# A change to a kernel

A Trainium2 kernel in raw Bass. Each change is traced through the code before it is run; then its result is given, and at the end why.

## The inputs

From the reference program:

~~~python
D_MODEL = 1024
BATCH = 1
SEQ = 256
DEPTH = 1
MEM_LEN = 256
D_MIX = D_MODEL
D_RWKV = D_MIX // 2
D_CONV = D_MIX - D_RWKV
RWKV_HEAD = 64
RWKV_HEADS = D_RWKV // RWKV_HEAD
CONV_WIDTH = 31
DECAY_LORA = 64
AAA_LORA = 64
MV_LORA = 32
GATE_LORA = 128
XA_HEADS = 4
XA_HEAD_DIM = D_MODEL // XA_HEADS
D_FF = -(-8 * D_MODEL // (3 * 256)) * 256
RMS_EPS = 1e-6
LN_EPS = 1e-5
GN_EPS = 64e-5
DECAY_SCALE = math.exp(-0.5)
N_RWKV_COLS = 3 * D_RWKV + DECAY_LORA + AAA_LORA + GATE_LORA
N_IN_FIRST = 2 * D_CONV + N_RWKV_COLS
N_IN_REST = N_IN_FIRST + MV_LORA
DEPTH_2 = 2
N_MIXERS = 2
N_A_LAYERS = (DEPTH_2 + N_MIXERS - 1) // N_MIXERS
N_B_LAYERS = DEPTH_2 // N_MIXERS
ATTN_HEAD_DIM = 128
ATTN_HEADS = D_MODEL // ATTN_HEAD_DIM
MOBA_BLOCK = 256
MOBA_TOPK = 3
Q_CHUNK = 128
ROPE_THETA = 10000.0
SSM_EXPAND = 2
SSM_D_INNER = SSM_EXPAND * D_MODEL
SSM_HEAD_DIM = 64
SSM_HEADS = SSM_D_INNER // SSM_HEAD_DIM
SSM_GROUPS = 8
SSM_HEADS_PER_GROUP = SSM_HEADS // SSM_GROUPS
def setup_inputs(seed=0):
    out = dict(first_inputs(seed))
    for name, value in second_inputs(seed + 1).items():
        if name != "x":
            out[name + "_2"] = value
    return out
def setup_inputs(seed=0):
    import zlib
    import numpy as np
    out = dict(_drawn_inputs(seed))
    spreads = {}
    factors = {'conv_ln_b': 3.551,
     'k_k': 7.281,
     'lnx_b': 4.956,
     'ffn1_norm_2': 3.38,
     'ffn2_norm_2': 3.835,
     'attn_q_norm_2': 8.0,
     'attn_k_norm_2': 8.0,
     'ssm_conv_b_2': 4.496,
     'ssm_norm_2': 8.103}
    for name, (base, spread) in spreads.items():
        noise = np.random.default_rng([zlib.crc32(name.encode()), seed]).standard_normal(out[name].shape)
        drawn = base * np.exp(spread * noise) if base else spread * noise
        out[name] = __import__('jax').numpy.asarray(drawn.astype(out[name].dtype))
    for name, factor in factors.items():
        out[name] = (out[name] * factor).astype(out[name].dtype)
    return out
~~~

## The kernel

This version passes the check below. Parts that the changes do not touch are left out, as marked.

~~~python
import math
from collections import namedtuple
from contextlib import ExitStack
import concourse.bass as bass
from concourse import mybir
F32 = mybir.dt.float32
F32R = mybir.dt.float32r
I32 = mybir.dt.int32
ALU = mybir.AluOpType
ACT = mybir.ActivationFunctionType
AX = mybir.AxisListType
P = 128
T = 256
TT = T // P
D = 1024
# ... lines 16 to 18 left out
HD = 64
# ... lines 20 to 25 left out
DECAY = math.exp(-0.5)
# ... lines 27 to 35 left out
PCOLS = [("gain", 80), ("ssm_norm", 16), ("mu", 14), ("w0", 4), ("a0", 4), ("k_k", 4), ("k_a", 4), ("r_k", 4),
         ("lnx_g", 4), ("lnx_b", 4), ("conv_w", 124), ("conv_b", 4), ("ln_g", 4), ("ln_b", 4),
         ("sconv_w", 128), ("sconv_b", 32), ("wa_up", 512), ("g_up", 512), ("w_dt", 256)]
# ... lines 39 to 45 stand in the diff
        out[name] = (at, width)
        at += width
    return out, at
# ... lines 49 to 51 left out
def build_program(nc, W, cols, rows, post_gains, consts, x_in, mem_in, pos_in, out):
    with ExitStack() as ctx:
# ... lines 54 to 65 left out
        xn_t = sb("x_normed", TT * D)
# ... lines 67 to 74 left out
        pos_i = sb("pos_i", TT, I32)
        ARENA = 20500
        arena = sb("arena", ARENA)
# ... lines 78 to 81 left out
        PS = ctx.enter_context(nc.psum_tensor("PS", [P, 8, 512], F32))
        def pc(name, i=0, n=1):
            at = PAT[name][0] + i
            return ptab[:, at:at + n]
# ... lines 86 to 88 left out
        def cn(name, i=0, n=None):
            at, w = CAT[name]
            n = w if n is None else n
            return ctab[:, at + i:at + i + n]
        ident = cn("ident")
        used_small = [0]
        def sm(n):
            used_small[0] += n
            assert used_small[0] <= 1400
# ... lines 98 to 111 stand in the diff
        r_f, k_f, v_f = Q_r[:, 0:1024], Q_r[:, 1024:2048], Q_r[:, 2048:3072]
        conv = region(o, 1024); o += 1024
        usig = conv
        MEM = region(o, 2048).rearrange("p (t d) -> p t d", t=TT)
        glu = region(o, 1024); o += 1024
        decay = region(o, 1024); o += 1024
        a_f = region(o, 1024); o += 1024
        g_f = region(o, 1024); o += 1024
        kk = region(o, 1024); o += 1024
        V_t = region(o, 1024).rearrange("p (t d) -> p t d", t=TT); o += 1024
# ... lines 122 to 128 stand in the diff
        Loff, Qi = sg_t[:, 0:512], sg_t[:, 512:1024]
        two = lambda ap: ap.rearrange("p (t d) -> p t d", t=TT)
        A_t = two(region(o, 1024)); o += 1024
        RU0, U0, XA = two(v_f), two(decay), two(sg_t[:])
        GT = a_f.rearrange("p (g c d) -> p g c d", g=2, c=4)
        RT = pin_r[:, 1024:2048]
# ... lines 135 to 141 stand in the diff
        Loffs, Qis = (Loff, a_f[:, 0:512]), (Qi, a_f[:, 512:1024])
        YF_r = xn_t[:]
        YF = YF_r.rearrange("p (c t) -> p c t", c=KC)
# ... lines 145 to 173 left out
        posf, trig, turns = sm(TT), sm(256), sm(256)
        nmax, psum_, rsum = sm(8), sm(8), sm(8)
        qkms, qkstd, qkr = sm(32), sm(32), sm(32)
        dta_r, dt_, dte, aexp = sm(64), sm(64), sm(64), sm(32)
        dta = dta_r.rearrange("p (t h) -> p t h", t=TT)
        nacs, dec0, eacs = sm(64), sm(32), sm(32)
        cvar, cstd, crstd, bst, bag = sm(2), sm(2), sm(2), sm(12), sm(4)
        ymean, ynvar, ynstd, ynrstd = sm(16), sm(16), sm(16), sm(16)
        ysms, ysstd, ysr = sm(16), sm(16), sm(16)
        NAMES = ("half_done hi_ready lo_ready hT_hi g_mult g_hi_ready yf_ready yf_hi o_hi o_ready ysT_hi "
# ... lines 184 to 198 stand in the diff
        loaded = [sem(f"loaded{r}") for r in range(R)]
        def done(eng, name, slot, i=0):
# ... lines 201 to 207 left out
        def _(pool):
            tt = nc.gpsimd.tensor_tensor
            c16 = lambda ap: ap.rearrange("p (s t) -> p s t", s=16)
            for k in range(3):
                if k:
                    pool.wait_ge(S.gain_read, k)
                else:
# ... lines 215 to 234 stand in the diff
                    tt(glu, glu, usig, ALU.mult).then_inc(S.glu_ready, 1)
                    pool.wait_ge(S.conv_ready, 1)
# ... lines 237 to 243 stand in the diff
                pool.wait_ge(S.qk_normed, q + 1)
                if q:
                    pool.wait_ge(S.qk_roped, q)
                for t in range(TT):
                    sin = tr[:, 0, t, :].unsqueeze(1).broadcast_to([P, 8, 64])
                    tt(w2[:, t, :, 0:64], s4[:, t, :, 64:128], sin, ALU.mult)
                    last = tt(w2[:, t, :, 64:128], s4[:, t, :, 0:64], sin, ALU.mult)
                last.then_inc(S.sin_ready, 1)
            pool.wait_ge(S.rows_loaded, 16)
            pool.wait_ge(S.sT_ready, 10)
            pool.wait_ge(S.decay2_done, 2)
            r4 = lambda ap: ap.rearrange("p (r d) -> p r d", r=4)
            b4 = lambda ap: ap.unsqueeze(2).broadcast_to([P, 4, 64])
            def gate(n):
# ... lines 258 to 260 left out
                tt(y, y, z_s[:, t, g * 256:(g + 1) * 256], ALU.mult).then_inc(S.g_yev, 1)
# ... lines 262 to 301 left out
        def _(pe):
            mm = nc.tensor.matmul
# ... lines 304 to 434 left out
            pe.wait_ge(S.consts_loaded, 16)
            norm(0)
# ... lines 437 to 443 stand in the diff
                    for q, rows_ in enumerate((slice(0, 64), slice(64, 128))):
                        for c in range(4):
                            at = PAT["wa_up"][0] + c * P
                            last = mm(PS[:, 4 + 2 * q + c // 2, c % 2 * T:(c % 2 + 1) * T], ptab[rows_, at:at + P],
                                      Q[rows_, 12, :], start=True, stop=True)
                    last.then_inc(S.wa_done, 1)
                if n == 4:
                    pe.wait_ge(S.a_ready, 1)
                    for c in range(4):
                        last = mm(PS[:, 6 + c // 2, c % 2 * T:(c % 2 + 1) * T], pc("g_up", c * P, P), Q[:, 13, :],
# ... lines 454 to 464 stand in the diff
            pe.wait_ge(S.pin_ready, 11)
            pe.wait_ge(S.ab_ready, 1)
            pe.wait_ge(S.rk_ready, 2)
            pe.wait_ge(S.g_ready, 1)
            banks = [0, 1, 2, 3, 6, 7]
            for q, src in enumerate((v_f, k_f, a_f)):
                for t in range(TT):
                    for c in range(4):
                        last = nc.tensor.transpose(PS[:, banks[2 * q + t], c * P:(c + 1) * P],
# ... lines 474 to 479 stand in the diff
                                               ident)
            last.then_inc(S.at_done, 1)
# ... lines 482 to 485 left out
            def gram(bank, lhs, rhs, t, at=0):
                for h, ch, c, hp, cp, tok in chunks(t):
                    last = mm(PS[cp:cp + 64, bank + h % 2, at + c * 64:at + (c + 1) * 64],
# ... lines 489 to 506 left out
            for lv in range(5):
# ... lines 508 to 510 left out
                if lv == 0:
                    pe.wait_ge(S.at_ready, 2)
                    for t in range(TT):
                        blockmul(6 + t, MTs[t], V_t[:, t, :], t).then_inc(S.ru_done, 1)
# ... lines 515 to 776 left out
        def _(act):
# ... lines 778 to 793 left out
            def stats(k, src=X, parts=0):
# ... lines 795 to 808 left out
                A(xn[:, 1, 512:1024], src[:, 1, 512:1024], ACT.Square, accum_out=ssq[:, 2:3]).then_inc(S.ssq_own, 1)
                act.wait_ge(S.ssq_own, 2 * k + 2)
                act.wait_ge(S.ms_ready, k + 1)
                A(std[:, 1:2], ssq[:, 2:3], ACT.Sqrt, bias=ms[:, 1:2], scale=1.0 / D).then_inc(S.std_ready, 1)
            def to_h(k):
                for c in range(KC):
                    act.wait_ge(S.xT_ready, 4 * k + c // 2 + 1)
# ... lines 816 to 822 left out
            def ysquare(k, bank, name, slot):
# ... lines 824 to 827 left out
                A(ystd[:, 0:1], yssq[:, 0:1], ACT.Sqrt, bias=eps, scale=1.0 / D).then_inc(S.ystd_ready, 1)
                act.wait_ge(S.y_half, k + 1)
# ... lines 830 to 834 left out
                A(ystd[:, 1:2], yssq[:, 2:3], ACT.Sqrt, bias=yms[:, 1:2], scale=1.0 / D).then_inc(S.ystd_ready, 1)
            def ffn(f):
                def silu(b, i=0, ii=0):
# ... lines 838 to 844 left out
                    act.wait_ge(S.g_mult, ii * 2 + (NB * f + b + 1))
                    A(g_hi[:, b % 2, :, :].rearrange("p j t -> p (j t)"), sg[:, b % 2, :], ACT.Copy)\
# ... lines 847 to 852 stand in the diff
                cursor[0] += LOOP * ((NB - 3) // 2 - 1)
                silu(NB - 1)
# ... lines 855 to 857 left out
            def attention(a, scale, causal):
                def exps(h):
                    act.wait_ge(S.nmax_ready, 4 * a + h + 1)
                    for t in range(TT):
                        keys, s = (P if causal and t == 0 else T), 2 * h + t
                        last = A(prob[:, s, 0:keys], PS[:, h, t * T:t * T + keys], ACT.Exp, bias=nmax[:, s:s + 1],
                                 scale=scale, accum_out=psum_[:, s:s + 1])
# ... lines 865 to 875 left out
            act.dma_start(ctab[:], consts).then_inc(S.consts_loaded, 16)
            act.dma_start(ptab[:], cols).then_inc(S.params_loaded, 16)
            act.dma_start(rtab[:], rows.broadcast_to([P, NR_])).then_inc(S.rows_loaded, 16)
            act.dma_start(pos_i[:], pos_in).then_inc(S.pos_loaded, 16)
# ... lines 880 to 885 left out
            split(3)
            act.wait_ge(S.pad_ready, 1)
# ... lines 888 to 897 stand in the diff
                    A(usig[:, (n - 9) * 512:(n - 8) * 512], PS[:, n % 4, :], ACT.Sigmoid).then_inc(S.pin_ready, 1)
                if n == 0:
                    act.wait_ge(S.q_mixed, 1)
                    A(Q[0:64, 12, :], Q[0:64, 12, :], ACT.Tanh).then_inc(S.lora_ready, 1)
                    A(Q[:, 13, :], Q[:, 13, :], ACT.Sigmoid).then_inc(S.lora_ready, 2)
                if n == 2:
                    act.wait_ge(S.q_mixed, 3)
                    for c in range(4):
                        last = A(kk[:, c * T:(c + 1) * T], Q[:, 4 + c, :], ACT.Copy, scale=pc("k_k", c))
                    last.then_inc(S.kkraw_ready, 1)
                    act.wait_ge(S.wa_done, 1)
                    for c in range(4):
                        A(decay[:, c * T:(c + 1) * T], PS[:, 4 + c // 2, c % 2 * T:(c % 2 + 1) * T], ACT.Sigmoid,
                          bias=pc("w0", c))
                    for c in range(4):
                        last = A(a_f[:, c * T:(c + 1) * T], PS[:, 6 + c // 2, c % 2 * T:(c % 2 + 1) * T], ACT.Sigmoid,
# ... lines 914 to 939 stand in the diff
                    A(Qis[t], PS[:, 3 * t, :], ACT.Copy).then_inc(S.invq_ready, 1)
                if lv == 0:
                    for t in range(TT):
                        act.wait_ge(S.ru_done, t + 1)
                        A(RU0[:, t, :], PS[:, 6 + t, :], ACT.Copy).then_inc(S.ru_ready, 1)
            for t in range(TT):
                act.wait_ge(S.u_done, t + 1)
                A(U0[:, t, :], PS[:, t, :], ACT.Copy).then_inc(S.u_ready, 1)
            for g in range(NCK):
# ... lines 949 to 964 stand in the diff
                act.wait_ge(S.yT_ready, n + 1)
                A(h_hi[:, cs, :], YF[:, cs, :], ACT.Copy).then_inc(S.yf_hi, 1)
# ... lines 967 to 975 left out
            for n in range(4):
                when_done("km", n)
                A(kmT[:, 2 * n:2 * n + 2, :], PS[:, 4 + n % 2, :].rearrange("p (c t) -> p c t", c=2), ACT.Copy)\
                    .then_inc(S.kmT_ready, 1)
# ... lines 980 to 982 left out
            for b in range(4):
                A(vm[:, b // 2, b % 2 * 512:(b % 2 + 1) * 512], PS[:, b, :], ACT.Copy).then_inc(S.vm_ready, 1)
# ... lines 985 to 990 left out
            def outputs(a, first, banks):
                for n in range(banks):
                    act.wait_ge(S.o_done, [0, 4, 6][a] + n + 1)
                    A(h_hi[:, first + 2 * n:first + 2 * n + 2, :], PS[:, n, :].rearrange("p (c t) -> p c t", c=2),
                      ACT.Copy).then_inc(S.o_hi, 1)
# ... lines 996 to 1043 left out
            def conv_silu(c):
                act.wait_ge(S.conv4_ready, c + 1)
                dst = (xsT if c < 16 else bcT)[:, c % 16, :]
                A(dst, ctmp[:, c // 2 % 4, c % 2 * T:(c % 2 + 1) * T], ACT.Silu).then_inc(S.xbc_ready, 1)
            for n in range(16):
# ... lines 1049 to 1051 left out
                for j in range(2):
                    c = 2 * n + j
                    A(ctmp[:, n % 4, j * T:(j + 1) * T], PS[:, 4 + n % 4, j * T:(j + 1) * T], ACT.Identity,
                      bias=pc("sconv_b", c), scale=pc("sconv_w", 3 * 32 + c)).then_inc(S.conv1_ready, 1)
# ... lines 1056 to 1063 left out
            for n in range(10):
                act.wait_ge(S.sT_done, n + 1)
                if n < 8:
                    dst = xtok[:, n // 4, n % 4 * 512:(n % 4 + 1) * 512]
                else:
                    dst = Btok[:, (n - 8) * 4:(n - 7) * 4, :].rearrange("p g n -> p (g n)")
# ... lines 1070 to 1077 left out
            for n in range(2 * G):
# ... lines 1079 to 1082 left out
                for r in range(4):
                    h = 4 * g + r
                    last = A(LT[:, b, r, :], PS[:, b, r * P:(r + 1) * P], ACT.Exp,
                             bias=nacs[:, t * 32 + h:t * 32 + h + 1])
# ... lines 1087 to 1100 left out
            for c in range(16):
# ... lines 1102 to 1105 left out
                A(h_hi[:, c % KC, :], PS[:, c // 2 % 4, c % 2 * T:(c % 2 + 1) * T], ACT.Copy,
                  scale=pc("ssm_norm", c)).then_inc(S.ysT_hi, 1)
# ... lines 1108 to 1112 left out
        def _(dve):
            v = nc.vector
            steps = [0]
            def step(ins):
                steps[0] += 1
                ins.then_inc(S.dve_step, 1)
                dve.wait_ge(S.dve_step, steps[0])
# ... lines 1120 to 1151 left out
            def ynorm(k, bank):
# ... lines 1153 to 1161 left out
                v.tensor_scalar(yms[:, 1:2], yssq[:, 1:2], 1.0 / D, 1e-6, ALU.mult, ALU.add).then_inc(S.yms_ready, 1)
# ... lines 1163 to 1171 left out
            def residual(bank, factor, name, slot):
# ... lines 1173 to 1177 left out
                v.scalar_tensor_tensor(X[:, 0, :], PS[:, bank:bank + 2, :].rearrange("p a b -> p (a b)"), factor, X[:, 0, :],
                                       ALU.mult, ALU.add).then_inc(S.x_part, 2)
                for h in range(2):
                    if h:
                        done(dve, name, slot)
                    else:
                        dve.wait_ge(S.y_half, first_of_n + 1)
# ... lines 1185 to 1190 stand in the diff
                    split(n + 6, i)
                    dve.wait_ge(S.half_done, LOOP * i + n + 4)
                    dve.wait_ge(S.silu_ready, ii * 2 + (NB * f + b + 1))
# ... lines 1194 to 1197 left out
                    v.tensor_tensor(g_lo[:, b % 2, :, :].rearrange("p j t -> p (j t)"), sg[:, b % 2, :],
                                    g_hi[:, b % 2, :, :].rearrange("p j t -> p (j t)").bitcast(F32),
# ... lines 1200 to 1205 stand in the diff
                cursor[0] += LOOP * ((NB - 3) // 2 - 1)
                hidden(NB - 1)
            def attention(a, scale, causal):
# ... lines 1209 to 1246 left out
            to_h(0)
            split(3)
# ... lines 1249 to 1262 stand in the diff
                split(min(cursor[0], 21))
# ... lines 1264 to 1336 stand in the diff
            def tap_steps(n):
                if len(taps) == 124:
                    dve.wait_ge(S.glu_ready, 1)
                for _ in range(min(n, len(taps))):
                    back, c = taps.pop(0)
                    cs = slice(c * T, (c + 1) * T)
                    weight = pc("conv_w", (30 - back) * 4 + c)
                    if back == 0:
                        last_ = v.tensor_scalar(conv[:, cs], glu[:, cs], weight, pc("conv_b", c), ALU.mult, ALU.add)
# ... lines 1346 to 1351 left out
                    elif not taps:
                        last_.then_inc(S.conv_ready, 1)
            for t in range(TT):
# ... lines 1355 to 1360 left out
                v.tensor_tensor(heads(XiT), grams(0, 256), m24(cn("off1T")), ALU.mult)
                v.tensor_tensor(heads(MT), grams(2, 0), m24(cn("s_lt_t")), ALU.mult)
                v.tensor_tensor(heads(RKT), grams(2, 256), m24(cn("s_le_t")), ALU.mult)
                v.tensor_tensor(heads(RBT), grams(6, 0), m24(cn("s_le_t")), ALU.mult).then_inc(S.gram_ready, 1)
                dve.wait_ge(S.gram_ready, t + 1)
                v.tensor_tensor(h8(XiT), h8(XiT), b8(cn("eye64")), ALU.add)
                step(v.tensor_tensor(h8(Xi), h8(NL), b8(cn("off", 0, 64)), ALU.mult))
                v.tensor_tensor(h8(Xi), h8(Xi), b8(cn("eye64")), ALU.add)
                v.tensor_tensor(h8(Loff), h8(NL), b8(cn("off", 64, 64)), ALU.mult).then_inc(S.inv_ready, 1)
# ... lines 1370 to 1377 left out
                        last = v.tensor_tensor(h8(Loff), h8(NL), b8(cn("off", (lv + 2) * 64, 64)), ALU.mult)
# ... lines 1379 to 1390 left out
            def carry(g, bank):
                dve.wait_ge(S.gt_done, g)
                v.tensor_tensor(GT[:, g - 1, :, :], PS[:, bank, :].rearrange("p (c d) -> p c d", c=4),
                                cn("pair").unsqueeze(1).broadcast_to([P, 4, P]), ALU.mult).then_inc(S.gt_ready, 1)
            for t in range(TT):
                dve.wait_ge(S.xa_done, t + 1)
                v.tensor_copy(XA[:, t, :], PS[:, 2 + t, :]).then_inc(S.xa_ready, 1)
# ... lines 1398 to 1400 left out
            dve.wait_ge(S.rt_done, 1)
            for t in range(TT):
                for ch in range(2):
                    part = slice(ch * 64, (ch + 1) * 64)
# ... lines 1405 to 1408 left out
                last.then_inc(S.rt_ready, 1)
# ... lines 1410 to 1415 left out
            def head_stats(t):
                ts, sq = slice(8 * t, 8 * t + 8), sqr[:, t * 512:(t + 1) * 512].rearrange("p (h d) -> p h d", h=8)
                dve.wait_ge(S.yc_ready, 2 * t + 2)
                step(v.tensor_reduce(ymean[:, ts], y8(t), AX.X, ALU.add))
                step(v.tensor_scalar(ymean[:, ts], ymean[:, ts], 1.0 / 64, None, ALU.mult))
                step(v.tensor_tensor(y8(t), y8(t), b8h(ymean, t), ALU.subtract))
                step(v.tensor_tensor(sq, y8(t), y8(t), ALU.mult))
                step(v.tensor_reduce(ynvar[:, ts], sq, AX.X, ALU.add))
            head_stats(0)
            dve.wait_ge(S.convT_done, 1)
            for t in range(TT):
                last = v.bn_stats(bst[:, 6 * t:6 * t + 6], PS[:, 4 + t, :])
            step(last)
# ... lines 1429 to 1436 stand in the diff
                                crstd[:, t:t + 1], ALU.subtract, ALU.mult).then_inc(S.cn_ready, 1)
            def yf_low(n):
                cs = [slice(0, 4), slice(4, 6), slice(6, 8)][n]
                dve.wait_ge(S.yf_hi, n + 1)
# ... lines 1441 to 1449 stand in the diff
            split(2 * FIRST["w_out"] + 5)
            for n in range(2):
                dve.wait_ge(S.ynT_done, n + 1)
                for c in (2 * n, 2 * n + 1):
                    last = v.scalar_tensor_tensor(YF[:, 4 + c, :], PS[:, 4 + n, c % 2 * T:(c % 2 + 1) * T], pc("lnx_g", c),
                                                  bonus[:, c * T:(c + 1) * T], ALU.mult, ALU.add)
                step(last)
                yt = YF[:, 4 + 2 * n:6 + 2 * n, :].rearrange("p c t -> p (c t)")
                v.tensor_tensor(yt, yt, g_f[:, n * 512:(n + 1) * 512], ALU.mult).then_inc(S.yT_ready, 1)
                dve.wait_ge(S.yT_ready, n + 1)
# ... lines 1460 to 1471 left out
            def outputs(a, first, banks):
                for n in range(banks):
                    dve.wait_ge(S.o_hi, [0, 4, 6][a] + n + 1)
                    cs = slice(first + 2 * n, first + 2 * n + 2)
                    v.tensor_tensor(h_lo[:, cs, :], PS[:, n, :].rearrange("p (c t) -> p c t", c=2),
                                    h_hi[:, cs, :].bitcast(F32), ALU.subtract).then_inc(S.o_ready, 1)
# ... lines 1478 to 1491 left out
            for q in range(2):
                when_done("qk"[q], 3)
                dve.wait_ge(S.qk_sq, q + 1)
                qs = slice(q * 16, (q + 1) * 16)
                step(v.tensor_reduce(qkms[:, qs], hd(rt1), AX.X, ALU.add))
                v.tensor_scalar(qkms[:, qs], qkms[:, qs], 1.0 / 128, 1e-6, ALU.mult, ALU.add).then_inc(S.qk_ms, 1)
            for q, (src, gain) in enumerate(((q_r, "q_gain"), (k_r, "k_gain"))):
                split(2 * FIRST["v"] + 3 + q)
                dve.wait_ge(S.qk_std, q + 1)
                qs = slice(q * 16, (q + 1) * 16)
# ... lines 1502 to 1547 left out
            for c in range(32):
# ... lines 1549 to 1552 left out
                dst = ctmp[:, c // 2 % 4, c % 2 * T:(c % 2 + 1) * T]
# ... lines 1554 to 1589 left out
            v.tensor_scalar(ysms, ysms, 1.0 / 256, 1e-6, ALU.mult, ALU.add).then_inc(S.ys_ms, 1)
# ... lines 1591 to 1608 left out
def constants():
    import numpy as np
    c = np.zeros((P, NC_), np.float32)
    def put(name, value):
        at, width = CAT[name]
        c[:, at:at + width] = np.asarray(value, np.float32).reshape(P, width)
# ... lines 1615 to 1617 left out
    put("pair", i // HD == j // HD)
    put("ones", np.ones((P, P)))
    put("upper", i <= j)
    put("future", np.where(j < i, -1e30, 0.0))
    put("s_lt_t", s < t)
    put("s_le_t", s <= t)
    put("eye64", s == t)
    def off(a, b, m):
# ... lines 1626 to 1631 stand in the diff
    import numpy as np
    import concourse.bacc as bacc
    from concourse.bass_utils import run_bass_kernel_spmd
    a = {name: np.asarray(value) for name, value in inputs.items()}
# ... lines 1636 to 1688 left out
~~~

## The check

Each version is built for the chip and then run in the instruction-level simulator with its race detector on. The run must end, and the outputs must be finite and agree with the reference within bounds. A version can fail by a data race, a semaphore race, a deadlock, NaN or inf, wrong values, a read of memory that it has not written, or a refusal by the build. The simulator fills memory that was never written with NaN and refuses most reads of bytes that still belong to an earlier tile.

## Change 1, to the kernel above

~~~diff
--- before.py
+++ after.py
@@ -39,7 +39,7 @@
 PROWS = [("q_gain", 128), ("k_gain", 128), ("dt_bias", 32), ("a_log", 32),
          ("d_skip", 32)]
 CCOLS = [("ident", 128), ("pair", 128), ("ones", 128), ("upper", 128), ("future", 128),
-         ("s_lt_t", 64), ("s_le_t", 64), ("eye64", 64), ("off1T", 64), ("off", 384), ("inv_freq", 64), ("zeros", 64)]
+         ("s_lt_t", 64), ("s_le_t", 64), ("eye64", 64), ("off1T", 64), ("off", 384), ("inv_freq", 64), ("pair32", 32), ("spread", 128)]
 def offsets(table):
     at, out = 0, {}
     for name, width in table:
@@ -98,14 +98,14 @@
             return small[:, used_small[0] - n:used_small[0]]
         ssq, ms, std, rstd = sm(4), sm(2), sm(2), sm(2)
         warm, eps = sm(1), sm(1)
+        mu_rest, ka_rest = sm(14), sm(4)
         yssq, yms, ystd, yrstd = sm(4), sm(2), sm(2), sm(2)
         def region(at, words):
             assert at + words <= ARENA, (at, words)
             return arena[:, at:at + words]
         o = 0
         pin_r = region(o, 3598); o += 3598
-        pin = pin_r[:, 0:2056].rearrange("p (q c t) -> p q c t", q=4, c=2)
-        Pc = pin_r[:, 2056:3096].rearrange("p (s t) -> p s t", s=16)
+        Pc = pin_r[:, 2558:3598].rearrange("p (s t) -> p s t", s=16)
         bonus = pin_r[:, 0:1024]
         Q_r = region(o, 3584); o += 3584
         Q = Q_r.rearrange("p (c t) -> p c t", c=14)
@@ -122,7 +122,7 @@
         K_t = xn_t[:, 0:1024].rearrange("p (t d) -> p t d", t=TT)
         B_t = xn_t[:, 1024:2048].rearrange("p (t d) -> p t d", t=TT)
         kept = [region(o + 512 * i, 512) for i in range(8)]; o += 8 * 512
-        invP = arena[:, o - 4 * 512:o - 2 * 512]
+        invP_at = o - 4 * 512
         newton = arena[:, o - 6 * 512:o - 4 * 512]
         MTs, RKTs, RBTs, XiTs = kept[0:2], kept[2:4], kept[4:6], kept[6:8]
         NL, Xi = decay[:, 0:512], decay[:, 512:1024]
@@ -135,7 +135,11 @@
         Zs = [ap.rearrange("p (c v) -> p c v", c=4) for ap in (kk[:, 0:512], kk[:, 512:1024], Q_r[:, 3072:3584])]
         Y = k_f.rearrange("p (t d) -> p t d", t=TT)
         sqr = a_f
-        tshift = kept[0]
+        c65 = lambda ap: ap.rearrange("p (s t) -> p s t", s=16)
+        Pc_r, dec65 = pin_r[:, 2558:3598], pin_r[:, 1024:2064]
+        inv65 = arena[:, invP_at:invP_at + 1040]
+        ones65 = xn_t[:, 0:1040]
+        inv16 = c65(inv65)[:, :, 1:65]
         tmp = region(o, 1024); o += 1024
         tmpb = V_t.rearrange("p t d -> p (t d)")
         NLs, Xis = (NL, k_f[:, 0:512]), (Xi, k_f[:, 512:1024])
@@ -184,15 +188,15 @@
                  "conv1_ready rounded_ready warm_ready x_part y_first g_dx dsplit_hi gain_loaded gain_read "
                  "params_loaded x_loaded mem_loaded pos_loaded out_stored dve_step ssq_ready ms_ready "
                  "std_ready xn_ready xT_ready hT_ready silu_ready act_ready yssq_ready yms_ready ystd_ready "
-                 "pad_ready pin_ready glu_ready q_mixed lora_ready wa_done g_done decay_ready a_ready g_ready "
-                 "kmT_ready vm_ready kkraw_ready kksq_ready kksum_done kkmax_ready bonus_in bonus_sum_done "
+                 "zero_ready ka_ready bonus_ready   pad_ready pin_ready glu_ready q_mixed lora_ready wa_done g_done decay_ready a_ready g_ready "
+                 "kmT_ready vm_ready kkraw_ready kksq_ready kksum_done kkmax_step bonus_in bonus_sum_done "
                  "ab_ready tok_done tok_ready gram_done gram_ready invq_done invq_ready invx_done inv_ready "
-                 "at_done at_ready ru_done ru_ready u_done u_ready xa_done xa_ready gt_done gt_ready rt_done rt_ready z_done z_ready yc_done yc_ready ynvar_ready ynstd_ready "
-                 "yn_ready ynT_done yT_ready conv_ready convT_done cvar_ready cstd_ready cn_ready cnT_done "
+                 "at_done at_ready ru_done ru_ready u_done u_ready xa_done xa_ready gt_done gt_ready rt_done rt_ready z_done z_ready yc_done yc_ready ynvar_step  "
+                 "yn_ready ynT_done yT_ready conv_ready convT_done cvar_step  cn_ready cnT_done "
                  "convY_ready score_done nmax_ready exp_ready prob_ready probT_done probT_ready o_done qT_ready "
-                 "x1_loaded ssq_own y_half consts_loaded sin_ready qk_normed kk_std rows_loaded diff_ready kk_used scan_done "
+                 "x1_loaded ssq_own y_half consts_loaded sin_ready qk_normed  rows_loaded kk_used scan_done "
                  "invP_ready rk_ready g_sum qk_evac qk_sq qk_ms qk_std qk_roped qkT_done qkT_ready v_ready "
-                 "ang_ready trig_ready dt_done dt_abs dt_exp dt_ln aneg dta_ready acs_done acs_ready decay2_done "
+                 "trig_step  dt_done dt_abs dt_exp dt_ln aneg dta_ready acs_done acs_ready decay2_done "
                  "conv4_ready xbc_ready z_ready2 sT_done sT_ready g_cb g_lt g_w g_y g_st g_stready g_xdt g_xdec "
                  "g_yev ys_sq ys_ms ys_std ysn_ready ysT_done ysT_ready").split()
         S = namedtuple("Signals", NAMES)(*[sem(n) for n in NAMES])
@@ -215,20 +219,19 @@
                     pool.wait_ge(S.pin_ready, 1)
                 pool.dma_start(post_gain[:], post_gains[k:k + 1, :].broadcast_to([P, D])).then_inc(S.gain_loaded, 16)
                 if k == 0:
-                    for n in range(7):
-                        if n == 3:
-                            pool.wait_ge(S.kkraw_ready, 1)
-                            tt(tmp, kk, kk, ALU.mult).then_inc(S.kksq_ready, 1)
-                        pool.wait_ge(S.pin_ready, 1 + n)
-                        if n:
-                            pool.wait_ge(S.q_mixed, n)
-                        tt(tshift.rearrange("p (c t) -> p c t", c=2), pin[:, n % 4, :, 0:T], pin[:, n % 4, :, 1:T + 1],
-                            ALU.subtract).then_inc(S.diff_ready, 1)
+                    pool.wait_ge(S.xT_ready, 4)
+                    nc.gpsimd.memset(ones65, 0.0).then_inc(S.zero_ready, 1)
+                    pool.wait_ge(S.zero_ready, 1)
+                    nc.gpsimd.memset(c65(ones65)[:, :, 0:1], 1.0)
+                    nc.gpsimd.memset(c65(dec65)[:, :, 0:1], 0.0)
+                    nc.gpsimd.memset(c65(inv65)[:, :, 0:1], 0.0).then_inc(S.zero_ready, 1)
+                    pool.wait_ge(S.kkraw_ready, 1)
+                    tt(tmp, kk, kk, ALU.mult).then_inc(S.kksq_ready, 1)
                     pool.wait_ge(S.bonus_in, 1)
                     pool.wait_ge(S.scan_done, 1)
                     tt(c16(r_f), c16(r_f), Pc[:, :, 1:65], ALU.mult)
                     pool.wait_ge(S.invP_ready, 1)
-                    tt(k_f, k_f, invP, ALU.mult).then_inc(S.rk_ready, 1)
+                    tt(c16(k_f), c16(k_f), inv16, ALU.mult).then_inc(S.rk_ready, 1)
                     pool.wait_ge(S.kk_used, 1)
                     tt(c16(kk), c16(kk), Pc[:, :, 0:64], ALU.mult).then_inc(S.rk_ready, 1)
                     pool.wait_ge(S.pin_ready, 11)
@@ -237,7 +240,7 @@
                     pool.wait_ge(S.yc_done, 4)
                     pool.dma_start(MEM, mem_in.rearrange("(t p) d -> p t d", p=P)).then_inc(S.mem_loaded, 16)
             tr = trig.rearrange("p (s t f) -> p s t f", s=2, t=TT)
-            pool.wait_ge(S.trig_ready, 1)
+            pool.wait_ge(S.trig_step, 2)
             for q, src in enumerate((q_r, k_r)):
                 s4 = src.rearrange("p (t h d) -> p t h d", t=TT, h=8)
                 w2 = rt2.rearrange("p (t h d) -> p t h d", t=TT, h=8)
@@ -437,7 +440,7 @@
             pe.wait_ge(S.params_loaded, 16)
             for n in range(11):
                 if n >= 4:
-                    pe.wait_ge(S.pin_ready, n - 3)
+                    pe.wait_ge(S.q_mixed, n - 3)
                 feat_slot(2 * n, n % 4, 0, None if n else 0)
                 if n == 2:
                     pe.wait_ge(S.lora_ready, 3)
@@ -454,11 +457,20 @@
                                   start=True, stop=True)
                     last.then_inc(S.g_done, 1)
                     pe.wait_ge(S.kksq_ready, 1)
-                    for c in range(2):
-                        last = mm(PS[:, 4 + c, :], cn("pair"), tmp[:, c * 512:(c + 1) * 512], start=True, stop=True)
+                    for c in range(4):
+                        last = mm(PS[32 * c:32 * c + 32, 4, 0:T], cn("pair32"), tmp[:, c * T:(c + 1) * T], start=True,
+                                  stop=True)
                     last.then_inc(S.kksum_done, 1)
+                if n == 6:
+                    pe.wait_ge(S.kkmax_step, 3)
+                    pe.wait_ge(S.g_ready, 1)
+                    for c in range(4):
+                        rows_ = slice(32 * c, 32 * c + 32)
+                        last = mm(PS[:, 4 + c, 0:T], cn("spread")[rows_, :], tmp[rows_, 0:T], start=True, stop=True)
+                    last.then_inc(S.kkmax_step, 1)
                 if n == 8:
                     pe.wait_ge(S.bonus_in, 1)
+                    pe.wait_ge(S.kk_used, 1)
                     for c in range(2):
                         last = mm(PS[:, 4 + c, :], cn("pair"), tmpb[:, c * 512:(c + 1) * 512], start=True, stop=True)
                     last.then_inc(S.bonus_sum_done, 1)
@@ -474,6 +486,7 @@
                                                    src[:, c * T + t * P:c * T + (t + 1) * P], ident)
             last.then_inc(S.tok_done, 1)
             pe.wait_ge(S.tok_ready, 6)
+            pe.wait_ge(S.bonus_ready, 1)
             for t in range(TT):
                 for c in range(4):
                     last = nc.tensor.transpose(PS[:, 4 + t, c * P:(c + 1) * P], kk[:, c * T + t * P:c * T + (t + 1) * P],
@@ -847,6 +860,9 @@
                         .then_inc(S.g_hi_ready, 1)
                 silu(0)
                 silu(1)
+                if f == 0:
+                    act.wait_ge(S.trig_step, 1)
+                    A(trig, trig, ACT.Sin).then_inc(S.trig_step, 1)
                 with act.Fori(0, (NB - 3) // 2) as i:
                     for b in (2, 3):
                         silu(b, i, i)
@@ -888,10 +904,10 @@
             for n in range(11):
                 when_done("w_in", n)
                 if n < 7:
-                    if n >= 4:
-                        act.wait_ge(S.q_mixed, n - 3)
-                    A(pin[:, n % 4, :, 1:T + 1], PS[:, n % 4, :].rearrange("p (c t) -> p c t", c=2), ACT.Copy)\
-                        .then_inc(S.pin_ready, 1)
+                    for j in range(2):
+                        c = [12, 4, 6, 0, 2, 8, 10][n] + j
+                        last = A(Q[:, c, :], PS[:, n % 4, j * T:(j + 1) * T], ACT.Copy, scale=mu_rest[:, c:c + 1])
+                    last.then_inc(S.pin_ready, 1)
                 elif n < 9:
                     A(glu[:, (n - 7) * 512:(n - 6) * 512], PS[:, n % 4, :], ACT.Copy).then_inc(S.pin_ready, 1)
                 else:
@@ -914,26 +930,26 @@
                                  bias=pc("a0", c))
                     last.then_inc(S.a_ready, 1)
                     act.wait_ge(S.a_ready, 1)
-                    A(invP, decay, ACT.Exp, scale=DECAY).then_inc(S.decay_ready, 1)
-                    act.wait_ge(S.decay_ready, 1)
-                    A(decay, decay, ACT.Exp, scale=-DECAY).then_inc(S.decay_ready, 1)
+                    for c in range(4):
+                        last = A(tmpb[:, c * T:(c + 1) * T], a_f[:, c * T:(c + 1) * T], ACT.Identity,
+                                 bias=ka_rest[:, c:c + 1], scale=pc("k_a", c))
+                    last.then_inc(S.ka_ready, 1)
+                    A(inv16, decay.rearrange("p (s t) -> p s t", s=16), ACT.Exp, scale=DECAY)
+                    A(c65(dec65)[:, :, 1:65], decay.rearrange("p (s t) -> p s t", s=16), ACT.Exp, scale=-DECAY)                        .then_inc(S.decay_ready, 1)
                 if n == 4:
                     act.wait_ge(S.g_done, 1)
                     A(g_f, PS[:, 6:8, :].rearrange("p a b -> p (a b)"), ACT.Copy).then_inc(S.g_ready, 1)
                 if n == 5:
-                    act.wait_ge(S.kkmax_ready, 1)
-                    A(tmp, tmp, ACT.Sqrt).then_inc(S.kk_std, 1)
+                    act.wait_ge(S.kkmax_step, 1)
+                    A(tmp[:, 0:T], tmp[:, 0:T], ACT.Sqrt).then_inc(S.kkmax_step, 1)
             split(25)
             act.wait_ge(S.tok_done, 1)
             for i, (bank, dst, t) in enumerate(((0, V_t, 0), (1, V_t, 1), (2, K_t, 0), (3, K_t, 1),
                                                 (6, B_t, 0), (7, B_t, 1))):
-                if i % 2 == 0:
-                    A(dst[:, t, :], PS[:, bank, :], ACT.Copy).then_inc(S.tok_ready, 1)
+                A(dst[:, t, :], PS[:, bank, :], ACT.Copy).then_inc(S.tok_ready, 1)
             act.wait_ge(S.at_done, 1)
             for t in range(TT):
                 A(A_t[:, t, :], PS[:, 4 + t, :], ACT.Copy).then_inc(S.at_ready, 1)
-            act.wait_ge(S.ang_ready, 1)
-            A(trig, trig, ACT.Sin).then_inc(S.trig_ready, 1)
             for lv in range(5):
                 for t in range(TT):
                     act.wait_ge(S.invq_done, 2 * lv + t + 1)
@@ -949,16 +965,16 @@
                 t, cp = g // 2, 64 * (g % 2)
                 act.wait_ge(S.yc_done, g + 1)
                 A(Y[cp:cp + 64, t, :], PS[cp:cp + 64, [3, 7, 0, 1][g], :], ACT.Copy).then_inc(S.yc_ready, 1)
-            act.wait_ge(S.cvar_ready, 1)
-            A(cstd, cvar, ACT.Sqrt).then_inc(S.cstd_ready, 1)
+            act.wait_ge(S.cvar_step, 1)
+            A(cstd, cvar, ACT.Sqrt).then_inc(S.cvar_step, 1)
             act.wait_ge(S.cnT_done, 1)
             for c in range(4):
                 A(YF[:, c, :], PS[:, 6 + c // 2, c % 2 * T:(c % 2 + 1) * T], ACT.Silu, bias=pc("ln_b", c),
                   scale=pc("ln_g", c)).then_inc(S.convY_ready, 1)
             act.wait_ge(S.convY_ready, 4)
             A(h_hi[:, 0:4, :], YF[:, 0:4, :], ACT.Copy).then_inc(S.yf_hi, 1)
-            act.wait_ge(S.ynvar_ready, 1)
-            A(ynstd, ynvar, ACT.Sqrt).then_inc(S.ynstd_ready, 1)
+            act.wait_ge(S.ynvar_step, 1)
+            A(ynstd, ynvar, ACT.Sqrt).then_inc(S.ynvar_step, 1)
             split(2 * FIRST["w_out"] + 5)
             for n in range(2):
                 cs = slice(4 + 2 * n, 6 + 2 * n)
@@ -1185,6 +1201,25 @@
                     hs = slice(h * 512, (h + 1) * 512)
                     v.scalar_tensor_tensor(X[:, 1, hs], PS[:, bank + 2 + h, :], factor, X[:, 1, hs],
                                            ALU.mult, ALU.add).then_inc(S.x_part, 1)
+            tr = trig.rearrange("p (s t f) -> p s t f", s=2, t=TT)
+            def angles():
+                dve.wait_ge(S.pos_loaded, 16)
+                step(v.tensor_copy(posf, pos_i[:]))
+                for t in range(TT):
+                    for s in range(2):
+                        last = v.tensor_scalar(tr[:, s, t, :], cn("inv_freq"), posf[:, t:t + 1], None, ALU.mult)
+                step(last)
+                magic = 12582912.0
+                for s in range(2):
+                    last = v.tensor_scalar(turns[:, s * 128:(s + 1) * 128], trig[:, s * 128:(s + 1) * 128],
+                                           1.0 / (2 * math.pi), 0.25 * s, ALU.mult, ALU.add)
+                step(last)
+                step(v.tensor_scalar(turns, turns, magic, None, ALU.add))
+                step(v.tensor_scalar(turns, turns, magic, None, ALU.subtract))
+                for part in (6.28125, 0.0019350051879882812, 3.019915981956753e-07):
+                    step(v.scalar_tensor_tensor(trig, turns, -part, trig, ALU.mult, ALU.add))
+                step(v.tensor_scalar(trig[:, 128:256], trig[:, 128:256], math.pi / 2, None, ALU.add))
+                v.tensor_scalar(trig, trig, 3.1415925, -3.1415925, ALU.min, ALU.max).then_inc(S.trig_step, 1)
             def ffn(f):
                 def hidden(b, i=0, ii=0):
                     n = ffn_half(f, "G", b)
@@ -1200,6 +1235,8 @@
                                     ALU.subtract).then_inc(S.act_ready, 1)
                 hidden(0)
                 hidden(1)
+                if f == 0:
+                    angles()
                 with dve.Fori(0, (NB - 3) // 2) as i:
                     for b in (2, 3):
                         hidden(b, i, i)
@@ -1249,14 +1286,15 @@
             v.tensor_copy(ident_r, ident)
             v.tensor_copy(future_r, cn("future"))
             v.tensor_copy(upper_r, cn("upper")).then_inc(S.rounded_ready, 1)
-            v.memset(pin_r[:, 0:2056].rearrange("p (c t) -> p c t", c=8)[:, :, 0:1], 0.0).then_inc(S.pad_ready, 1)
+            v.tensor_scalar(ka_rest, pc("k_a", 0, 4), -1.0, 1.0, ALU.mult, ALU.add)
+            v.tensor_scalar(mu_rest, pc("mu", 0, 14), -1.0, 1.0, ALU.mult, ALU.add).then_inc(S.pad_ready, 1)
             def shift(n):
                 split(2 * n + 4)
-                dve.wait_ge(S.diff_ready, 1 + n)
+                dve.wait_ge(S.pin_ready, 1 + n)
                 c = [12, 4, 6, 0, 2, 8, 10][n]
                 for j in range(2):
-                    last = v.scalar_tensor_tensor(Q[:, c + j, :], tshift[:, j * T:(j + 1) * T], pc("mu", c + j),
-                                                  pin[:, n % 4, j, 1:T + 1], ALU.mult, ALU.add)
+                    last = v.scalar_tensor_tensor(Q[:, c + j, 1:T], PS[:, n % 4, j * T:(j + 1) * T - 1], pc("mu", c + j),
+                                                  Q[:, c + j, 1:T], ALU.mult, ALU.add)
                 last.then_inc(S.q_mixed, 1)
                 dve.wait_ge(S.q_mixed, n + 1)
             def more():
@@ -1264,73 +1302,41 @@
             c16 = lambda ap: ap.rearrange("p (s t) -> p s t", s=16)
             Pinc = Pc[:, :, 1:65]
             shift(0)
-            step(v.memset(Pc[:, :, 0:1], 1.0))
             shift(1)
             shift(2)
             shift(3)
-            dve.wait_ge(S.a_ready, 1)
-            for c in range(4):
-                last = v.tensor_scalar(tmpb[:, c * T:(c + 1) * T], a_f[:, c * T:(c + 1) * T], -1.0, pc("k_a", c),
-                                       ALU.add, ALU.mult)
-            step(last)
-            step(v.scalar_tensor_tensor(k_f, tmpb, 1.0, k_f, ALU.add, ALU.mult))
+            dve.wait_ge(S.ka_ready, 1)
+            step(v.tensor_tensor(k_f, tmpb, k_f, ALU.mult))
             shift(4)
             for c in range(4):
                 cs = slice(c * T, (c + 1) * T)
                 last = v.scalar_tensor_tensor(tmpb[:, cs], r_f[:, cs], pc("r_k", c), k_f[:, cs], ALU.mult, ALU.mult)
             last.then_inc(S.bonus_in, 1)
-            dve.wait_ge(S.decay_ready, 2)
-            for q in range(16):
-                last = v.tensor_tensor_scan(Pc[:, q, 1:65], decay[:, q * 64:(q + 1) * 64], cn("zeros"), 1.0,
-                                            ALU.mult, ALU.add)
-            last.then_inc(S.scan_done, 1)
-            for q in range(16):
-                qs = slice(q * 64, (q + 1) * 64)
-                last = v.tensor_tensor_scan(invP[:, qs], invP[:, qs], cn("zeros"), 1.0, ALU.mult, ALU.add)
-            step(last)
+            dve.wait_ge(S.decay_ready, 1)
+            dve.wait_ge(S.zero_ready, 2)
+            v.tensor_tensor_scan(Pc_r, dec65, ones65, 0.0, ALU.mult, ALU.add).then_inc(S.scan_done, 1)
+            step(v.tensor_tensor_scan(inv65, inv65, ones65, 0.0, ALU.mult, ALU.add))
             dve.wait_ge(S.scan_done, 1)
-            step(v.scalar_tensor_tensor(c16(newton), Pinc, -1.0, c16(invP), ALU.mult, ALU.mult))
-            v.scalar_tensor_tensor(invP, newton, 2.0, invP, ALU.add, ALU.mult).then_inc(S.invP_ready, 1)
+            step(v.scalar_tensor_tensor(c16(newton), Pinc, -1.0, inv16, ALU.mult, ALU.mult))
+            v.scalar_tensor_tensor(inv16, c16(newton), 2.0, inv16, ALU.add, ALU.mult).then_inc(S.invP_ready, 1)
             dve.wait_ge(S.kksum_done, 1)
-            v.tensor_scalar(tmp, PS[:, 4:6, :].rearrange("p a b -> p (a b)"), 1e-24, None, ALU.max)\
-                .then_inc(S.kkmax_ready, 1)
+            v.tensor_scalar(tmp[:, 0:T], PS[:, 4, 0:T], 1e-24, None, ALU.max).then_inc(S.kkmax_step, 1)
             shift(5)
             dve.wait_ge(S.invP_ready, 1)
             dve.wait_ge(S.kkraw_ready, 1)
-            dve.wait_ge(S.kk_std, 1)
-            step(v.reciprocal(tmp, tmp))
-            step(v.tensor_tensor(kk, kk, tmp, ALU.mult))
+            dve.wait_ge(S.kkmax_step, 2)
+            v.reciprocal(tmp[:, 0:T], tmp[:, 0:T]).then_inc(S.kkmax_step, 1)
             shift(6)
+            dve.wait_ge(S.kkmax_step, 4)
+            c4 = lambda ap: ap.rearrange("p (c t) -> p c t", c=4)
+            step(v.tensor_tensor(c4(kk), c4(kk), PS[:, 4:8, 0:T], ALU.mult))
             v.scalar_tensor_tensor(a_f, kk, -1.0, a_f, ALU.mult, ALU.mult).then_inc(S.kk_used, 1)
             dve.wait_ge(S.kk_used, 1)
             more()
-            v.tensor_tensor(a_f, a_f, invP, ALU.mult).then_inc(S.ab_ready, 1)
+            v.tensor_tensor(c16(a_f), c16(a_f), inv16, ALU.mult).then_inc(S.ab_ready, 1)
             split(25)
             dve.wait_ge(S.bonus_sum_done, 1)
-            v.tensor_tensor(bonus, PS[:, 4:6, :].rearrange("p a b -> p (a b)"), v_f, ALU.mult)
-            dve.wait_ge(S.tok_done, 1)
-            for i, (bank, dst, t) in enumerate(((0, V_t, 0), (1, V_t, 1), (2, K_t, 0), (3, K_t, 1),
-                                                (6, B_t, 0), (7, B_t, 1))):
-                if i % 2 == 1:
-                    v.tensor_copy(dst[:, t, :], PS[:, bank, :]).then_inc(S.tok_ready, 1)
-            dve.wait_ge(S.pos_loaded, 16)
-            step(v.tensor_copy(posf, pos_i[:]))
-            tr = trig.rearrange("p (s t f) -> p s t f", s=2, t=TT)
-            for t in range(TT):
-                for s in range(2):
-                    last = v.tensor_scalar(tr[:, s, t, :], cn("inv_freq"), posf[:, t:t + 1], None, ALU.mult)
-            step(last)
-            magic = 12582912.0
-            for s in range(2):
-                last = v.tensor_scalar(turns[:, s * 128:(s + 1) * 128], trig[:, s * 128:(s + 1) * 128],
-                                       1.0 / (2 * math.pi), 0.25 * s, ALU.mult, ALU.add)
-            step(last)
-            step(v.tensor_scalar(turns, turns, magic, None, ALU.add))
-            step(v.tensor_scalar(turns, turns, magic, None, ALU.subtract))
-            for part in (6.28125, 0.0019350051879882812, 3.019915981956753e-07):
-                step(v.scalar_tensor_tensor(trig, turns, -part, trig, ALU.mult, ALU.add))
-            step(v.tensor_scalar(trig[:, 128:256], trig[:, 128:256], math.pi / 2, None, ALU.add))
-            v.tensor_scalar(trig, trig, 3.1415925, -3.1415925, ALU.min, ALU.max).then_inc(S.ang_ready, 1)
+            v.tensor_tensor(bonus, PS[:, 4:6, :].rearrange("p a b -> p (a b)"), v_f, ALU.mult).then_inc(S.bonus_ready, 1)
             h8 = lambda ap: ap.rearrange("p (h t) -> p h t", h=8)
             b8 = lambda m: m.unsqueeze(1).broadcast_to([P, 8, 64])
             taps = [(back, c) for back in range(31) for c in range(4)]
@@ -1429,8 +1435,8 @@
             for t in range(TT):
                 last = v.bn_aggr(bag[:, 2 * t:2 * t + 2], bst[:, 6 * t:6 * t + 6])
             step(last)
-            v.tensor_scalar(cvar, bag[:, 1:4:2], 1e-5, None, ALU.add).then_inc(S.cvar_ready, 1)
-            dve.wait_ge(S.cstd_ready, 1)
+            v.tensor_scalar(cvar, bag[:, 1:4:2], 1e-5, None, ALU.add).then_inc(S.cvar_step, 1)
+            dve.wait_ge(S.cvar_step, 2)
             step(v.reciprocal(crstd, cstd))
             for t in range(TT):
                 v.tensor_scalar(tmp[:, t * 512:(t + 1) * 512], PS[:, 4 + t, :], bag[:, 2 * t:2 * t + 1],
@@ -1441,9 +1447,9 @@
                 v.tensor_tensor(h_lo[:, cs, :], YF[:, cs, :], h_hi[:, cs, :].bitcast(F32), ALU.subtract)\
                     .then_inc(S.yf_ready, 1)
             head_stats(1)
-            v.tensor_scalar(ynvar, ynvar, 1.0 / 64, 64e-5, ALU.mult, ALU.add).then_inc(S.ynvar_ready, 1)
+            v.tensor_scalar(ynvar, ynvar, 1.0 / 64, 64e-5, ALU.mult, ALU.add).then_inc(S.ynvar_step, 1)
             yf_low(0)
-            dve.wait_ge(S.ynstd_ready, 1)
+            dve.wait_ge(S.ynvar_step, 2)
             step(v.reciprocal(ynrstd, ynstd))
             for t in range(TT):
                 v.tensor_tensor(y8(t), y8(t), b8h(ynrstd, t), ALU.mult).then_inc(S.yn_ready, 1)
@@ -1626,6 +1632,8 @@
         return (a > b) & (a // (2 * m) == b // (2 * m)) & (a // m != b // m)
     put("off1T", off(t, s, 1))
     put("off", np.stack([off(s, t, 2 ** lv) for lv in range(6)], 1))
+    put("pair32", i // HD == np.arange(32)[None, :])
+    put("spread", i % 32 == j // HD)
     put("inv_freq", np.broadcast_to(np.float32(10000.0) ** (-np.arange(64, dtype=np.float32) / np.float32(64)), (P, 64)))
     return c
 def kernel(**inputs):
~~~

### Trace

1. Hunks in order.
- CCOLS: drops `zeros` (64), adds `pair32` (32) and `spread` (128).
- Small columns: `mu_rest`, `ka_rest`, 18 words. `pin` goes; `Pc` moves to `pin_r[2558:3598]`.
- `invP` becomes `inv65` (1040 words); new `dec65`, `ones65`, `inv16`; `tshift` goes.
- Names: `kkmax_step`, `cvar_step`, `ynvar_step`, `trig_step`, `zero_ready`, `ka_ready`, `bonus_ready`.
- Pool: the token-shift differences go; four memsets come.
- PE: slot wait becomes `q_mixed`; 32-row `kksum`; spread matmuls at n == 6; `kk_used` at n == 8; `bonus_ready` before the A transposes.
- ACT: projections evacuate into `Q`; `ka` and exps change; all six `tok` copies; Sin moves to ffn 0.
- DVE: shift reads PSUM; one long scan each; angles move to ffn 0; norm steps renamed.
- Host: two new tables.

2. Token shift values. ACT writes `Q = PS*(1-mu)`, then DVE adds `PS[:, n % 4, j*T:(j+1)*T-1]*mu` into `Q[:, c+j, 1:T]`. Column 0 keeps cur*(1-mu), as the old zero pad gave. Both engines use list `[12,4,6,0,2,8,10]`. `mu_rest` and `ka_rest` precede `pad_ready`, which ACT waits for before the loop. Their source `ptab` was already a DVE operand in the old shift; the earlier wait lies in omitted lines. Values agree.

3. Do ACT and DVE meet in one bank? DVE waits `pin_ready, 1 + n`, which ACT increments at its second half-bank copy. PE reuses the bank at n+4: n=4 waits `q_mixed` 1, n=7 waits 4, n=10 waits 7. So bank 0 at n=4 follows shift(0), bank 3 at n=7 follows shift(3), bank 2 at n=10 follows shift(6). After the loop `pin_ready, 11` covers the plain copies. Closed by the `q_mixed` wait.

4. Scan inputs. `dec65` spans 1024..2064 of `pin_r`; `bonus` ends at 1024 and `Pc` starts at 2558. Pool puts 0 at each segment head and 1 in the matching column of `ones65`, zero elsewhere. The state becomes 0*state+1 = 1 and then dec*state+0. Segment 0, 7 and 15 (head word 975) all restart; 16*65 = 1040 fills the row. `Pc[:, :, 0:1]` becomes 1, as the removed memset gave. The inverse scan likewise restarts; exp(0.607*64) is about 7e16, so 0 times it is 0, not NaN.

5. Who writes those bytes first? The `ones65` memset follows `xT_ready` 4, after PE has transposed all four pairs of normed X (`to_h` waits up to 4 for k=0). The second memset waits `zero_ready` 1, and the third group ends in `zero_ready` 2, on which DVE waits. ACT writes only columns 1..64, disjoint from Pool's heads, and `decay_ready` covers both exps. The exps read `decay` behind ACT's `a_ready` wait.

6. `inv65` is 16 words longer than `invP`: does it run into live data? It starts at kept[4], covers kept[4] and kept[5] (1024 words) and 16 words of kept[6], which is `XiTs[0]`. That is written in the gram stage. Its matmuls follow `rk_ready` 2 and `ab_ready`, after the last readers of `inv16`. `newton` is kept[2..3], no overlap. `ones65` lies over `K_t` and 16 words of `B_t`; ACT writes these after `tok_done`, and PE reaches that only after `ab_ready`. Closed.

7. Key factor. ACT computes a*k_a + (1-k_a), equal to 1+(a-1)*k_a. DVE waits `ka_ready`, which also follows ACT's raw kk copies from `k_f`, so overwriting `k_f` is ordered. The later rewrite of `tmpb` follows a `step`.

8. kk norm. `pair32` gives rows 32c and 32c+1 the two head sums and zeros in rows 2..31. All 128 partitions of bank 4 columns 0..255 are written by four M=32 matmuls, c=0 at 0 and c=3 at 96. The zero rows become 1e-24, then 1e-12, then 1e12. `spread[i, j] = i%32 == j//64` multiplies them by 0 and hands row 0 or 1 to 64 outputs: finite and correct. Starts 0/32/64/96 are the ones the Trainium skill's TensorE page names for row and column tiles. The column tiles share bank 4 on disjoint quadrants, which the PSUM page allows; the K=32 row tiles write banks 4, 5, 6, 7, one each, so its row-tile warning does not bite.

9. Banks 4..7 before the spread: `kkmax_step` 3 follows DVE's read of bank 4; `g_ready` follows ACT's read of 6 and 7; bank 5's read by the decay sigmoid precedes `a_ready`, awaited at n == 4. Afterwards DVE reads four banks, one PSUM operand, and `kk_used` holds the n == 8 matmuls off 4 and 5. Closed.

10. `kkmax_step` has three writers. DVE makes 1; ACT waits 1, makes 2; DVE waits 2, makes 3; PE waits 3, makes 4; DVE waits 4. Each increment follows the previous, so no wait has two possible fillers. `cvar_step`, `ynvar_step` and `trig_step` are the same with two.

11. Could the new PE waits close a cycle? At n=6 PE has already issued feature 6, needing `q_mixed` 3. The block needs DVE's reciprocal, hence shift(5), hence `pin_ready` 6, hence PE's n=5, earlier. ACT's Sqrt at n=5 needs DVE's max, which needs `kksum_done` from n=4 and `decay_ready` from ACT n=2. DVE waits for 4 after shift(6), needing `pin_ready` 7 from feature 6, before the block. At n=8 `kk_used` needs these and Pool's `zero_ready` 2. The ring waits inside `split` are omitted; the printed split targets are unchanged, and shift(5)'s `split(14)` precedes the reciprocal. No cycle among printed lines.

12. `bonus` and tok copies. DVE's share is gone and ACT gives all six `tok_ready`. The A transposes into banks 4 and 5 now need DVE's bonus read to end: `pe.wait_ge(S.bonus_ready, 1)` closes that. It also orders the read of `v_f` ahead of `RU0`.

13. Angles. In ffn 0, DVE runs after `hidden(1)`, outside the Fori, so the `dve_step` count is static. ACT has finished `silu(1)` before waiting, so no cycle. Pool waits `trig_step` 2 before rope; DVE's cosine comes after `qk_std`, which ACT raises later than Sin provided ffn 0 precedes it. The call order is omitted; the rope belongs to the second layer.

14. Small: listed columns come to 1174 before and 1192 after, under 1400 unless omitted lines add over 208. Tables grow 96 words. Removed `zeros` has no printed reader left.

15. No printed access is unordered and each formula matches the old. The riskiest new access is the spread into banks 4..7 with its read; `kkmax_step`, `g_ready` and `kk_used` close it. Remaining doubt is the builder's view of 32-row tiles at 96 and omitted aliases of `pin_r[3096:3598]`. The forecast is a pass.

Verdict before the run: it passes the check (chance of passing: 80 in 100).

### Result

The version passed the check. It also gave the right result on a Trainium2 chip.

## Why change 1 passed

A near version failed with a data race:

~~~text
PsumBankConflict: PSUM bank conflict (core 0): PE WRITE(PS) and the earlier PE WRITE(PS) both use PSUM bank 4, partitions 0-31, and nothing orders them: the earlier instruction is PE instruction #369 and engine PE is only synchronized with PE instructions through #320. PSUM collision: two Tensor Engine matmuls from different row tiles (stationary operands at SBUF partitions 0 and 32, tiling mode 32x128) write the same PSUM bank quadrant (partitions 0-127 and 0-127) without ordering. The PE array runs different row tiles of one tiling mode concurrently; on trn2 this is NRT error 1004 (PSUM_COLLISION) at 4 or more fp32 columns per matmul and silently wrong sums at 1-2 columns.
[cut]
~~~

From that version to this one:

~~~diff
--- before.py
+++ after.py
@@ -464,8 +464,8 @@
                 if n == 6:
                     pe.wait_ge(S.kkmax_step, 3)
+                    pe.wait_ge(S.g_ready, 1)
                     for c in range(4):
                         rows_ = slice(32 * c, 32 * c + 32)
-                        last = mm(PS[:, 4 + c // 2, c % 2 * T:(c % 2 + 1) * T], cn("spread")[rows_, :], tmp[rows_, 0:T],
-                                  start=True, stop=True)
+                        last = mm(PS[:, 4 + c, 0:T], cn("spread")[rows_, :], tmp[rows_, 0:T], start=True, stop=True)
                     last.then_inc(S.kkmax_step, 1)
                 if n == 8:
@@ -1329,5 +1329,6 @@
             shift(6)
             dve.wait_ge(S.kkmax_step, 4)
-            step(v.tensor_tensor(kk, kk, PS[:, 4:6, :].rearrange("p a b -> p (a b)"), ALU.mult))
+            c4 = lambda ap: ap.rearrange("p (c t) -> p c t", c=4)
+            step(v.tensor_tensor(c4(kk), c4(kk), PS[:, 4:8, 0:T], ALU.mult))
             v.scalar_tensor_tensor(a_f, kk, -1.0, a_f, ALU.mult, ALU.mult).then_inc(S.kk_used, 1)
             dve.wait_ge(S.kk_used, 1)
~~~

The place most easily broken is the new "spread" product at `n == 6`. Its four matmuls take stationary rows `slice(32 * c, 32 * c + 32)`, so they are four different row tiles, and each writes all 128 partitions. The message and the Trainium skill's PSUM page give the rule: different row tiles of one tiling mode may not write one PSUM bank quadrant without ordering, because the array runs them concurrently.

`last = mm(PS[:, 4 + c, 0:T], ...)` keeps it right: c = 0..3 go to banks 4, 5, 6 and 7, one each. The near version used `PS[:, 4 + c // 2, c % 2 * T:(c % 2 + 1) * T]`, so c = 0 and c = 1 shared bank 4 at disjoint columns. The message names exactly that: bank 4, stationary operands at partitions 0 and 32, outputs on partitions 0-127. Disjoint columns did not help.

Spreading to four banks brings in 6 and 7, which held the gate product that ACT reads into `g_f`; the added `pe.wait_ge(S.g_ready, 1)` orders that read first. The DVE side reads the matching layout, `PS[:, 4:8, 0:T]`, after `kkmax_step` 4, and `kk_used` keeps the `n == 8` matmuls off banks 4 and 5 until then.

The trace in hindsight. The forecast was right. Step 8 decided it: it separated the `kksum` column tiles, which share bank 4 on disjoint quadrants, from the spread's row tiles, "one each" in banks 4 to 7. Step 9 added the `g_ready` and `kk_used` waits.

Recounted: 16*65 = 1040; `inv65` runs 1040 - 1024 = 16 words into `kept[6]`; CCOLS goes from 1408 to 1504 words, the 96 that step 14 names; `kkmax_step` 1 to 4 alternates correctly. Step 14's count of small columns is false: the printed `sm` calls come to 1142 before and 1160 after, not 1174 and 1192, so omitted lines may add 240, not 208. The growth of 18 and the conclusion stand.

Step 11 rested on omitted `split` waits, step 13 on the omitted call order, and step 14 on omitted small columns. The pass settles, as far as this check goes, the closing doubts, 32-row tiles at 96 and aliases of `pin_r[3096:3598]`; the chip's right result was reported separately.

To carry over. When a matmul is split into 32-row stationary slices at different start partitions, check that no two slices write the same PSUM bank quadrant unordered, even at disjoint columns, and that earlier readers of every bank added for this are waited for.
